# A change to a kernel

A Trainium2 kernel in raw Bass. Each change is traced through the code before it is run; then its result is given, and at the end why.

## The inputs

From the reference program:

~~~python
D_MODEL = 1024
BATCH = 1
SEQ = 256
DEPTH = 2
GRID_W = 64
ROPE_THETA = 10000.0
BLK = 128
N_BRANCH = 4
HEAD_DIM = 64
BRANCH_W = 512
LN_EPS = 1e-5
NEG_INF = -1e30
SWA_HEADS = 8
SWA_KV_HEADS = 2
SWA_WINDOW = 128
MLA_HEADS = 8
MLA_Q_RANK = 384
MLA_KV_RANK = 256
MLA_NOPE = 64
MLA_ROPE = 32
MLA_V = 64
DIFF_HEADS = 4
DIFF_QK = 64
DIFF_V = 128
NAT_HEADS = 8
NAT_KR_MAX = 8
NAT_KC = 16
PEER_HEADS = 8
PEER_NKEYS = 128
PEER_EXPERTS = PEER_NKEYS * PEER_NKEYS
PEER_DKEY = 256
PEER_TOPK = 16
PEER_TOK_BLK = 128
DN_ALPHA = (2 * DEPTH) ** 0.25
DN_BETA = (8 * DEPTH) ** -0.25
IN_WIDTHS = (
    SWA_HEADS * HEAD_DIM, SWA_KV_HEADS * HEAD_DIM, SWA_KV_HEADS * HEAD_DIM,
    MLA_Q_RANK, MLA_KV_RANK, MLA_ROPE,
    DIFF_HEADS * 2 * DIFF_QK, DIFF_HEADS * 2 * DIFF_QK, DIFF_HEADS * DIFF_V,
    NAT_HEADS * HEAD_DIM, NAT_HEADS * HEAD_DIM, NAT_HEADS * HEAD_DIM,
)
IN_SPLITS = tuple(int(v) for v in np.cumsum(IN_WIDTHS)[:-1])
D_IN = int(sum(IN_WIDTHS))
D_FF = 2816
def setup_inputs(seed=0):
    out = dict(first_inputs(seed))
    for name, value in second_inputs(seed + 1).items():
        if name != "x":
            out[name + "_2"] = value
    return out
def setup_inputs(seed=0):
    import zlib
    import numpy as np
    out = dict(_drawn_inputs(seed))
    spreads = {}
    factors = {'ada_b': 4.914,
     'swa_sink': 8.0,
     'mla_q_norm': 8.0,
     'mla_q_up': 7.953,
     'mla_kv_norm': 8.0,
     'mla_kv_up': 3.57,
     'diff_lambda_q1': 8.0,
     'diff_lambda_k1': 8.0,
     'diff_lambda_q2': 8.0,
     'diff_lambda_k2': 8.0,
     'diff_subln': 8.0,
     'nat_rpb': 8.0,
     'w_gate': 2.84,
     'ada_b_2': 3.763,
     'norm_mix_2': 8.0,
     'norm_ffn_2': 6.911,
     'gdn_norm_2': 8.0,
     'pool_scale_2': 2.851,
     'att_q_norm_2': 8.0,
     'att_k_norm_2': 8.0,
     'ffn_conv_b_2': 24.926}
    for name, (base, spread) in spreads.items():
        noise = np.random.default_rng([zlib.crc32(name.encode()), seed]).standard_normal(out[name].shape)
        drawn = base * np.exp(spread * noise) if base else spread * noise
        out[name] = jnp.asarray(drawn.astype(out[name].dtype))
    for name, factor in factors.items():
        out[name] = (out[name] * factor).astype(out[name].dtype)
    return out
~~~

## The kernel

This version passes the check below. Parts that the changes do not touch are left out, as marked.

~~~python
import itertools
import math
from contextlib import ExitStack, contextmanager
import concourse.bass as bass
from concourse import mybir
F32 = mybir.dt.float32
U32 = mybir.dt.uint32
FR = mybir.dt.float32r
ACT = mybir.ActivationFunctionType
ALU = mybir.AluOpType
AX = mybir.AxisListType
REDUCE = bass.bass_isa.ReduceOp
P = 128
# ... lines 14 to 29 left out
EARLY, LATE = 20, 6
NKEYS = 128
class Chain:
    def __init__(self, engine, sem, base=0):
        self.engine, self.sem, self.base, self.n = engine, sem, base, 0
# ... lines 35 to 41 left out
    def sb(self, name, shape, dt=F32):
        return self.stack.enter_context(self.nc.sbuf_tensor(f"{self.name}_{name}", shape, dt))
# ... lines 44 to 49 left out
def runs_of(sems):
# ... lines 51 to 53 left out
    return [range(first, last + 1) for first, last in zip(firsts, lasts)]
# ... lines 55 to 82 left out
        self.memory, self.at = memory, 0
# ... lines 84 to 89 left out
class Parts:
# ... lines 91 to 93 left out
    def write_hi(self, act, at, value):
        return act.activation(self.hi[at], value, ACT.Copy)
    def write_lo(self, dve, at, value):
        return dve.tensor_tensor(self.lo[at], value, self.hi[at].bitcast(F32), ALU.subtract)
# ... lines 98 to 104 left out
class Pieces:
    K = 4
# ... lines 107 to 142 left out
        at = bass.ds(col, self.CW)
# ... lines 144 to 174 left out
class TurnedNorm:
# ... lines 176 to 198 left out
    def turn_rows(self, pe):
        pe.wait_ge(self.row_in, 16)
        pe.transpose(self.ps[:, 0, 0, 0:2 * KD], self.rows[:], self.g.ident[0:2 * KD, 0:2 * KD]).then_inc(self.row_turned, 1)
    def turn(self, pe, b, after_columns=True):
        if after_columns:
            pe.wait_ge(self.cols_done, 1)
        for h in range(2):
            pe.wait_ge(self.u_done[b], h + 1 if b else 1)
            for k in range(h * 4, h * 4 + 4):
                mm = pe.transpose(self.ps[:, b, k], self.u[:, b, k * P:(k + 1) * P], self.g.ident[:])
# ... lines 209 to 241 left out
    def second_rows(self, dve, link):
        dve.wait_ge(self.root_done, 2)
        link(dve.reciprocal(self.rstd[:, 1], self.sd[:, 1]))
        for h in range(2):
# ... lines 246 to 248 left out
            else:
                ins = dve.tensor_scalar(self.u[:, 1, at], self.x[:, 1, at], self.mv[:, 1, 0:1], self.rstd[:, 1],
                                        ALU.subtract, ALU.mult)
# ... lines 252 to 275 left out
def first_norm(nc, name, g, consts, c_all, x_in, ada_w, ada_b, x, uP, memory, ahead):
    WIDE, HK, UNITS = 512, KD // 2, 2 * D // 512
    ON_VECTOR, ON_TENSOR = (0, 1), (2, 3)
    with stage(nc, name) as s:
        c16 = s.sb("c16", [P, 2, KD])
        room = Room(memory[0])
        wide = [Room(memory[1]).tile(KD, WIDE), s.sb("wide", [P, KD, WIDE])[:], room.tile(KD, WIDE), room.tile(KD, WIDE)]
# ... lines 283 to 297 left out
        with nc.Block() as block:
            @block.sync
            def _(sync):
                def load_wide(v, h):
                    at = slice(h * HK, (h + 1) * HK)
                    sync.dma_start(wide[v][:, at], w[:, at, v * WIDE:(v + 1) * WIDE]).then_inc(wide_in[v][h], 16)
# ... lines 304 to 314 left out
            def _(pe):
                def row_products(j, h):
                    v = ON_TENSOR[j]
                    pe.wait_ge(wide_in[v][h], 16)
                    for k in range(h * HK, (h + 1) * HK):
                        mm = pe.matmul(ps_r[0:1, j], g.silu[:, 0, k:k + 1], wide[v][:, k], start=k == 0, stop=k == KD - 1)
# ... lines 321 to 336 left out
                pe.transpose(ps_c[:, 2 * KD:4 * KD], bias[:], g.ident[0:2 * KD, 0:2 * KD]).then_inc(bias_turned, 1)
# ... lines 338 to 350 left out
            def _(act):
                act.dma_start(g.ident[:], consts[0]).then_inc(ident_in, 16)
# ... lines 353 to 359 left out
                for j in range(2):
                    act.wait_ge(row_summed, j + 1)
                    act.activation(row[:, j], ps_r[0:1, j], ACT.Copy).then_inc(row_done, 1)
# ... lines 363 to 367 left out
            def _(dve):
                link = Chain(dve, link_v)
                def add_up(j):
                    v, h = divmod(j, 2)
                    dve.wait_ge(wide_in[v][h], 16)
                    for k in range(h * HK, (h + 1) * HK):
                        scalar = g.silu[:, 0, k:k + 1]
                        if k == 0:
                            link(dve.tensor_scalar(acc[:, v], wide[v][:, k], scalar, None, ALU.mult))
                        else:
                            link(dve.scalar_tensor_tensor(out=acc[:, v], in0=wide[v][:, k], scalar=scalar, in1=acc[:, v],
# ... lines 379 to 402 left out
def turn_in(pe, ps, src, chunks, ident, ready, turned, first=0):
    bank = first
    for b in range(TB):
        pe.wait_ge(ready, b + 1)
        for c0 in range(0, chunks, 4):
            for c in range(c0, min(c0 + 4, chunks)):
                mm = pe.transpose(ps[:, bank, (c - c0) * P:(c - c0 + 1) * P], src[:, b, c * P:(c + 1) * P], ident[:])
            mm.then_inc(turned, 1)
            bank += 1
def turn_out(act, ps, dst, chunk0, chunks, turned, done=None, first=0):
    bank = first
    for b in range(TB):
        for c0 in range(0, chunks, 4):
            n = min(4, chunks - c0)
            act.wait_ge(turned, bank - first + 1)
            ins = act.activation(dst[:, chunk0 + c0:chunk0 + c0 + n, b * P:(b + 1) * P],
                                 ps[:, bank, 0:n * P].rearrange("p (c t) -> p c t", c=n), ACT.Copy)
# ... lines 420 to 434 left out
def project_and_prepare(nc, name, g, xP, pre, proj, scratch, qsw, q_gain, kv_gain, q_up, kv_up, mq, mkv, kcat, rope64, rope32):
    NW, HALVES, CHUNKS = IN_W, 2, len(IN_ORDER)
# ... lines 437 to 440 left out
    with stage(nc, name) as s:
# ... lines 442 to 459 left out
        with nc.Block() as block:
# ... lines 461 to 474 left out
            def _(pe):
# ... lines 476 to 488 left out
                for n in range(CHUNKS):
# ... lines 490 to 499 left out
                    if n == 4:
                        turn_in(pe, ps_h, cn, CH, g.ident, cn_done, turned)
# ... lines 502 to 507 left out
            def _(act):
                def copy_out(n):
                    at = IN_ORDER[n] * NW
                    act.wait_ge(pieces.used, n * HALVES + (HALVES + 2))
                    act.activation(proj[:, :, at:at + NW], ps[:, n % 2, :, 0:NW], ACT.Copy).then_inc(copied, 1)
                def ups_out(b):
                    for bank, (dst, width) in enumerate(((mq, QW), (mq, QW), (mkv, KVW), (mkv, KVW))):
                        h = bank % 2
                        act.wait_ge(mm_done, 4 * b + bank + 1)
                        act.activation(dst[:, b, h * width:(h + 1) * width], ps_h[:, bank, 0:width], ACT.Copy).then_inc(up_done, 1)
# ... lines 518 to 620 left out
def attend(nc, name, g, proj, qsw, mq, mkv, kcat, out, masks, nat_rows, sink_row, lams_rows, lam_init, subln_row, outP, then_load):
# ... lines 622 to 655 left out
    with stage(nc, name) as s:
# ... lines 657 to 667 left out
        qkT = s.sb("qkT", [P, 2, 2, 2 * T])
# ... lines 669 to 698 left out
        with nc.Block() as block:
# ... lines 700 to 724 left out
            def _(pe):
                def turn(i, j):
                    kind, h = STEPS[i]
                    rows = MLA_QK if kind == "mla" else P
                    if j < blocks(kind):
# ... lines 730 to 734 left out
                        for b in range(TB):
                            q, k = sources(kind, h, b)[j]
                            pe.transpose(ps_t[0:rows, b * P:(b + 1) * P], q, g.ident[:])
                            mm = pe.transpose(ps_t[0:rows, T + b * P:T + (b + 1) * P], k, g.ident[:])
                        mm.then_inc(turned, 1)
                def scores(i):
# ... lines 741 to 744 left out
                    for hh in range(2):
                        for b in range(TB):
                            if kind == "mla":
                                q, k = qkT[0:MLA_QK, i % 2, hh, b * P:(b + 1) * P], qkT[0:MLA_QK, i % 2, hh, T:2 * T]
                            else:
                                q = qkT[hh * 64:(hh + 1) * 64, i % 2, 0, b * P:(b + 1) * P]
                                k = qkT[hh * 64:(hh + 1) * 64, i % 2, 0, T:2 * T]
                            mm = pe.matmul(ps_s[:, i % 2, 2 * hh + b], q, k, start=True, stop=True)
                    mm.then_inc(qk_done, 1)
                def turn_probs(i):
# ... lines 755 to 758 left out
                    for t in range(4):
                        for kb in range(TB):
                            mm = pe.transpose(ps_p[:, (2 * t + kb) * P:(2 * t + kb + 1) * P],
                                              prob[:, i % 2, t, kb * P:(kb + 1) * P], g.ident[:])
# ... lines 763 to 775 left out
                def late_turn(i):
# ... lines 777 to 785 left out
                    for c in range(4):
                        mm = pe.transpose(ps_t[:, c * P:(c + 1) * P], out[:, b, at + c * P:at + (c + 1) * P], g.ident[:])
# ... lines 788 to 803 left out
                for b in range(TB):
                    for c in range(4):
                        mm = pe.transpose(ps_s[:, b, :, :].rearrange("p a b -> p (a b)")[:, c * P:(c + 1) * P],
                                          out[:, b, at + c * P:at + (c + 1) * P], g.ident[:])
                    mm.then_inc(final_turned, 1)
            @block.scalar
            def _(act):
                def turn_copy(i):
# ... lines 812 to 815 left out
                    for j in range(blocks(kind)):
                        act.wait_ge(turned, turned_before[i] + j + 1)
                        act.activation(qkT[0:rows, i % 2, j], ps_t[0:rows], ACT.Copy).then_inc(qkT_done, 1)
# ... lines 819 to 835 left out
                def probs_copy(i):
# ... lines 837 to 839 left out
                    act.activation(pT[:, i % 2, HALF:], ps_p[:, HALF:], ACT.Copy).then_inc(pT_act_done, 1)
# ... lines 841 to 867 left out
            def _(dve):
# ... lines 869 to 875 left out
                def lambda_rest():
                    dve.wait_ge(lam_exp, 1)
                    link(dve.tensor_tensor(nlam[:], lexp[:, 1:2], lexp[:, 0:1], ALU.subtract))
                    link(dve.tensor_tensor(nlam[:], nlam[:], linit[:, 0:1], ALU.subtract))
                    link(dve.tensor_scalar(subln[:], subln[:], linit[:, 1:2], None, ALU.mult))
                def maxima(i):
# ... lines 882 to 902 left out
                    else:
                        link(dve.tensor_reduce(mx[:, i % 2], ps_s[:, i % 2], AX.X, ALU.max))
# ... lines 905 to 926 left out
                def norm_diff():
                    dve.wait_ge(out_done, PER_KIND)
                    dout = out[:, :, BR["diff"]:BR["diff"] + 512]
                    for b in range(TB):
                        link(dve.tensor_tensor(dsq, dout[:, b], dout[:, b], ALU.mult))
                        link(dve.tensor_reduce(dss[:, b], dsq.rearrange("p (h e) -> p h e", h=4), AX.X, ALU.add))
# ... lines 933 to 969 left out
class MergeWeights(Ahead):
    NW, PER = 512, 3
# ... lines 972 to 1032 left out
def merge_branches(nc, name, uP, oP, pre, merged, mod, then_load):
    NW, NB = MergeWeights.NW, 4
# ... lines 1035 to 1135 left out
class Residual:
# ... lines 1137 to 1155 left out
        at = slice(h * 512, (h + 1) * 512)
# ... lines 1157 to 1160 left out
        link(dve.scalar_tensor_tensor(out=r, in0=self.x[:, b, at], scalar=DN_ALPHA, in1=r, op0=ALU.mult, op1=ALU.add))
# ... lines 1162 to 1165 left out
    def centre(self, dve, link, b):
        dve.wait_ge(self.rows_in, 16 if self.held else 32)
        link(dve.scalar_tensor_tensor(out=self.r[:, b], in0=self.r[:, b], scalar=self.mv[:, b, 0:1], in1=self.g[:],
                                      op0=ALU.subtract, op1=ALU.mult))
# ... lines 1170 to 1172 left out
        link(dve.scalar_tensor_tensor(out=self.x[:, b], in0=self.r[:, b], scalar=self.sd[:, b], in1=self.b[:],
                                      op0=ALU.mult, op1=ALU.add))
# ... lines 1175 to 1183 left out
        at = slice(h * 512, (h + 1) * 512)
# ... lines 1185 to 1191 left out
def turn_project_norm(nc, name, g, src, pre, x, gate_row, ln_rows, row, gain_cols, uP, uT, ahead, room=None, spare=None, parts_too=True):
    NW, NQ = 512, 4
    with stage(nc, name) as s:
# ... lines 1195 to 1201 left out
        parts = [parts_of(q) for q in range(NQ)]
# ... lines 1203 to 1210 left out
        with nc.Block() as block:
# ... lines 1212 to 1218 left out
            def _(pe):
                for b in range(TB):
                    for h in range(2):
                        for c in range(4 * h, 4 * h + 4):
                            mm = pe.transpose(ps_t[:, b, h, (c - 4 * h) * P:(c - 4 * h + 1) * P], src[:, b, c * P:(c + 1) * P], g.ident[:])
                        mm.then_inc(turned, 1)
                for b in range(TB):
# ... lines 1226 to 1228 left out
                    for q in range(NQ):
# ... lines 1230 to 1240 left out
                stay_awake(pe, y[:, 0, 0:T], g.ident[:], x[:, 0, 0:T], 2)
            @block.scalar
            def _(act):
# ... lines 1244 to 1255 left out
                for q in range(1, NQ):
# ... lines 1257 to 1272 left out
            def _(dve):
# ... lines 1274 to 1290 left out
                for q in range(1, NQ):
# ... lines 1292 to 1313 left out
def choose_and_gate(nc, name, g, uT, uP, pre, keys, slotT, us, kept, table, room, then_load):
    H, K = PEER_H, TOPK
    RING = pre.slots
    GRP, ON_ACT, GROUPS = 4, 2, T // 4
    WIDE, NARROW = 4, 4
# ... lines 1319 to 1322 left out
    with stage(nc, name) as s:
# ... lines 1324 to 1362 left out
        with nc.Block() as block:
# ... lines 1364 to 1379 left out
            def _(pe):
# ... lines 1381 to 1406 left out
                def turn_slots(b):
                    pe.wait_ge(slots_done, b + 1)
                    for j in range(3):
                        mm = pe.transpose(ps[:, b, j * P:(j + 1) * P], slots[:, b, j], g.ident[:])
# ... lines 1411 to 1435 left out
            def _(act):
                def scores_out(n):
# ... lines 1438 to 1440 left out
                    act.activation(scores[:, n % 2], ps_s[:, n % 2, 0:TB * NKEYS].rearrange("p (b n) -> p b n", b=TB),
                                   ACT.Copy).then_inc(sc_done, 1)
# ... lines 1443 to 1448 left out
                def slots_out(b):
                    act.wait_ge(turned, b + 1)
                    act.activation(slotT[:, :, b * P:(b + 1) * P], ps[:, b, 0:3 * P].rearrange("p (c t) -> p c t", c=3),
                                   ACT.Copy).then_inc(slots_kept, 1)
# ... lines 1453 to 1466 left out
                def gates_out(n):
                    act.wait_ge(gates_done, n + 1)
                    act.activation(table[:, :, n * GRP:(n + 1) * GRP], ps_g[:, n % 2].rearrange("p (t i) -> p i t", t=GRP),
                                   ACT.Copy).then_inc(gates_kept, 1)
                for at in u_halves:
                    uP.write_hi(act, at, uT[at]).then_inc(uP_hi, 1)
                for n in range(PEER_G):
# ... lines 1474 to 1476 left out
                    act.activation(qT[:, n % 2], ps_q[:, n % 2, 0:T], ACT.Copy).then_inc(qT_done, 1)
# ... lines 1478 to 1497 left out
            def _(dve):
# ... lines 1499 to 1524 left out
                for b in range(TB):
                    link(dve.tensor_copy(sub_f[:], sub_i[:, b]))
                    pair = sub[:, b].rearrange("p (h two) k -> p h two k", two=2)
                    wide = cand[:, :, 0:WIDE * K].rearrange("p h (i j) -> p h i j", i=WIDE)
                    narrow = cand[:, :, WIDE * K:].rearrange("p h (i j) -> p h i j", j=NARROW)
                    dve.tensor_tensor(wide, pair[:, :, 0, 0:WIDE].unsqueeze(3).to_broadcast([P, H, WIDE, K]),
# ... lines 1531 to 1534 left out
                    dve.tensor_tensor(e[:], top[:], top[:, :, 0:1].to_broadcast([P, H, K]), ALU.subtract).then_inc(shifted, 1)
# ... lines 1536 to 1540 left out
                    link(dve.scalar_tensor_tensor(out=half_f[:, 0], in0=pos_f[:, 2], scalar=float(WIDE * K // NARROW - WIDE), in1=pos_f[:, 1],
                                                  op0=ALU.subtract, op1=ALU.max))
                    link(dve.tensor_scalar(edge[:], half_f[:, 0], float(NARROW), float(WIDE * (K - NARROW)), ALU.mult, ALU.add))
                    link(dve.scalar_tensor_tensor(out=place[:], in0=half_f[:, 0], scalar=float(K), in1=edge[:], op0=ALU.mult, op1=ALU.min))
                    link(dve.tensor_tensor(half_f[:, 1], pos_f[:, 0], place[:], ALU.subtract))
                    fpair = ranked[:].rearrange("p (h two) k -> p h two k", two=2)
                    for j in range(2):
                        dve.tensor_tensor(hit[:, j], fpair[:, :, j].unsqueeze(2).to_broadcast([P, H, K, K]),
                                          half_f[:, j].unsqueeze(3).to_broadcast([P, H, K, K]), ALU.subtract).then_inc(apart, 1)
                    dve.wait_ge(exp_done, b + 1)
                    link(dve.tensor_reduce(tot[:], e[:], AX.X, ALU.add))
# ... lines 1552 to 1554 left out
                    for j in range(2):
                        dve.wait_ge(apart_abs, 2 * b + j + 1)
                        ins = dve.tensor_reduce(slots[:, b, j], hit[:, j].rearrange("p h k m -> p (h k) m"), AX.X, ALU.min)
# ... lines 1558 to 1571 left out
def experts(nc, name, uP, table, kept, sources, pre_v, y, silu, ada, mods, spread, gate_row, gain_row):
# ... lines 1573 to 1578 left out
    with stage(nc, name) as s:
# ... lines 1580 to 1591 left out
        def v_users(n, c):
            last = n - 2 if n < EARLY - 1 else n - 1
            return 0 if last < 0 else 2 * last + c + 1
# ... lines 1595 to 1619 left out
        with nc.Block() as block:
# ... lines 1621 to 1690 left out
            def _(act):
# ... lines 1692 to 1696 left out
                def early(n):
                    act.wait_ge(pre_v.loaded[n % RING], (n // RING + 1) * 16)
                    for c in range(2):
                        act.wait_ge(v_used, 2 + v_users(n, c))
                        act.activation(v_part(n, c)[0], pre_v.tiles[n % RING][0][:, c * 512:(c + 1) * 512], ACT.Copy).then_inc(v_hi, 1)
# ... lines 1702 to 1735 left out
            def _(dve):
# ... lines 1737 to 1741 left out
                def early(n):
# ... lines 1743 to 1746 left out
                    for c in range(2):
                        hi, lo = v_part(n, c)
                        dve.wait_ge(v_hi, n * 2 + (c + 1))
                        dve.tensor_tensor(lo, pre_v.tiles[n % RING][0][:, c * 512:(c + 1) * 512], hi.bitcast(F32), ALU.subtract).then_inc(v_split, 1)
# ... lines 1751 to 1776 left out
def residual_norm_turn(nc, name, g, x, y, kept, gate_row, ln_rows, row, gain_cols, uP, uT, ahead):
    with stage(nc, name) as s:
# ... lines 1779 to 1784 left out
        with nc.Block() as block:
# ... lines 1786 to 1792 left out
            def _(pe):
# ... lines 1794 to 1796 left out
                stay_awake(pe, y[:, 0, 0:T], g.ident[:], x[:, 0, 0:T], 2)
# ... lines 1798 to 1828 left out
GDN_H, GDN_D = 4, 128
NPROB = GDN_H * TB
# ... lines 1831 to 1842 left out
def delta_inputs(nc, name, g, hT, uP, pre, pre_z, small, pool, zp, qkT, vT, rates, spread, out, ahead):
# ... lines 1844 to 1846 left out
    with stage(nc, name) as s:
# ... lines 1848 to 1872 left out
        with nc.Block() as block:
# ... lines 1874 to 1883 left out
            def _(pe):
# ... lines 1885 to 1917 left out
                for b in range(TB):
                    mm = pe.transpose(ps_ba[:, BA_T + b * 8:BA_T + (b + 1) * 8], ba8[:, b * P:(b + 1) * P],
                                      g.ident[0:2 * GDN_H, 0:2 * GDN_H])
# ... lines 1921 to 1951 left out
            def _(act):
                link = Chain(act, link_a)
                def raw_out(n):
# ... lines 1955 to 1957 left out
                    act.activation(raw[:, n % 2, PAD:], ps_x[:, n % 2, 0:T], ACT.Copy).then_inc(raw_done, 1)
# ... lines 1959 to 1973 left out
                act.activation(ba8[:], ps_ba[0:2 * GDN_H, 0:T], ACT.Copy).then_inc(ba_kept, 1)
# ... lines 1975 to 1977 left out
                link(act.activation(ba[:], ps_ba[:, BA_T:BA_T + 16].rearrange("p (b h) -> p b h", b=TB), ACT.Copy))
# ... lines 1979 to 2003 left out
                act.activation(zp[:, :, 512:], ps_z[:], ACT.Copy).then_inc(zpool_kept, 1)
                act.wait_ge(pk_done, 1)
                act.activation(pooled[:], ps_n[:], ACT.Copy).then_inc(pooled_done, 1)
                act.wait_ge(z_done, 4)
                act.activation(zp[:, :, 0:512], ps_x[:], ACT.Copy)
            @block.vector
            def _(dve):
# ... lines 2011 to 2016 left out
                                                       in1=conv[:, n], op0=ALU.mult, op1=ALU.add)
                        if j < PAD - 1:
                            link(ins)
                    ins.then_inc(conv_done, 1)
                def z_lo(i):
                    dve.wait_ge(pre_z.loaded[Z_ORDER[i]], 16)
                    dve.wait_ge(hi_done, i + 1)
                    zw[i % 2].write_lo(dve, slice(None), pre_z.tiles[Z_ORDER[i]][0][:]).then_inc(lo_done, 1)
                def one_over(at):
                    link(dve.reciprocal(sq[:, at], sq[:, at]))
                link(dve.memset(raw[:, :, 0:PAD], 0.0))
                dve.memset(eps[:], RMS_EPS)
                dve.memset(ones[:], 1.0).then_inc(set_up, 1)
                dve.wait_ge(small.loaded, small.all)
                convolve(0)
                convolve(1)
                dve.wait_ge(ba_out, 1)
                link(dve.tensor_tensor(pos[:], ba[:, :, GDN_H:], dtb[:].unsqueeze(1).to_broadcast([P, TB, GDN_H]), ALU.add))
                link(dve.tensor_scalar(absa[:], pos[:], -1.0, None, ALU.mult))
                dve.tensor_tensor(absa[:], absa[:], pos[:], ALU.max).then_inc(a_done, 1)
                link(dve.tensor_scalar(pos[:], pos[:], 0.0, None, ALU.max))
                convolve(2)
                dve.wait_ge(sp_done, 1)
                link(dve.tensor_tensor(pos[:], pos[:], absa[:], ALU.add))
                link(dve.tensor_tensor(decay[:], pos[:], alog[:].unsqueeze(1).to_broadcast([P, TB, GDN_H]), ALU.mult))
                link(dve.tensor_scalar(decay[:], decay[:], -1.0, None, ALU.mult))
                dve.sem_inc(g_done, 1)
                convolve(3)
                dve.tensor_copy(spread[:, 0], rates[:, 0].unsqueeze(2).to_broadcast([P, NPROB, P]))
                convolve(4)
                dve.tensor_copy(spread[:, 1], decay[:].rearrange("p b h -> p (b h)").unsqueeze(2).to_broadcast([P, NPROB, P]))
                convolve(5)
                z_lo(0)
                convolve(6)
                dve.wait_ge(gc_done, 1)
                dve.tensor_copy(rates[:, 1], ps_ba[:, GC:GC + NPROB])
                dve.tensor_scalar(rates[:, 2], ps_ba[:, GC:GC + NPROB], -1.0, None, ALU.mult)
                convolve(7)
                z_lo(1)
                for n in range(8, QKV_TILES):
                    convolve(n)
                dve.wait_ge(root_done, 1)
                one_over(slice(0, 4))
                dve.scalar_tensor_tensor(out=qkT[:, 0:4], in0=sq[:, 0:4], scalar=float(GDN_D) ** -0.5, in1=conv[:, 0:4],
                                         op0=ALU.mult, op1=ALU.mult)
                z_lo(2)
                dve.wait_ge(root_done, 2)
                one_over(slice(4, 6))
                z_lo(3)
                one_over(slice(6, 8))
                dve.tensor_tensor(qkT[:, 4:8], sq[:, 4:8], conv[:, 4:8], ALU.mult)
                dve.wait_ge(pool.loaded, pool.all)
                dve.wait_ge(py_done, 1)
                dve.tensor_tensor(out[:, :, 512:1024], ps_z[:], pool["pscale"][:].unsqueeze(1).to_broadcast([P, TB, 512]), ALU.mult)
def delta_rule(nc, name, g, qkT, vT, rates, spread, rows, zp, pool, out, ahead):
    NQ, LEVELS, HQ = NPROB, 7, NPROB // 2
    with stage(nc, name) as s:
        def wide(n):
            return s.sb(n, [P, NQ, P])
# ... lines 2076 to 2083 stand in the diff
        pA, pB, pC, pD = (s.ps(n, [P, NQ, P]) for n in ("pA", "pB", "pC", "pD"))
        osb, osq = M1, M2
        tA, tB, tC, tD = s.sem("tA"), s.sem("tB"), s.sem("tC"), s.sem("tD")
        fA, fB, fC, fD = s.sem("fA"), s.sem("fB"), s.sem("fC"), s.sem("fD")
        link_v, link_a = s.sem("link_v"), s.sem("link_a")
        ein_done, ET_done, LT_done, L_done = s.sem("ein_done"), s.sem("ET_done"), s.sem("LT_done"), s.sem("L_done")
        cols_done, eg_done, masked = s.sem("cols_done"), s.sem("eg_done"), s.sem("masked")
        X_done, XT_done, sides_done, it_done = s.sem("X_done"), s.sem("XT_done"), s.sem("sides_done"), s.sem("it_done")
        S_done, w_done, vn_done, o_done = s.sem("S_done"), s.sem("w_done"), s.sem("vn_done"), s.sem("o_done")
        osq_done, oss_done, oroot_done = s.sem("osq_done"), s.sem("oss_done"), s.sem("oroot_done")
# ... lines 2094 to 2101 stand in the diff
            return 3 + 2 * (j - 1) + (h + 1)
        def level_tD(j, h):
            return 2 + 2 * (j - 1) + (h + 1)
        def bc(col):
            return col.unsqueeze(2).to_broadcast([P, col.shape[1], P])
        def all_of(m, n):
            return m.unsqueeze(1).to_broadcast([P, n, P])
        with nc.Block() as block:
            @block.sync
            def _(sync):
                for first in ahead:
                    first(sync)
            @block.tensor
            def _(pe):
                def half_of(h):
                    return range(h * HQ, (h + 1) * HQ)
                pe.wait_ge(rows.loaded, rows.all)
                for p, c, h in probs:
                    mm = pe.matmul(pC[:, p], spread[:, 1, p], tri_sb[:], start=True, stop=True)
                mm.then_inc(tC, 1)
                for p, c, h in probs:
                    mm = pe.matmul(pD[:, p], spread[:, 0, p], g.ident[:], start=True, stop=True)
                mm.then_inc(tD, 1)
                for p, c, h in probs:
                    k = qkT[:, 4 + h, c * P:(c + 1) * P]
                    mm = pe.matmul(pA[:, p], k, k, start=True, stop=True)
                mm.then_inc(tA, 1)
                for p, c, h in probs:
                    mm = pe.transpose(pB[:, p], vT[:, h, c * P:(c + 1) * P], g.ident[:])
                mm.then_inc(tB, 1)
                pe.wait_ge(fD, 1)
                for p, c, h in probs:
                    mm = pe.transpose(pD[:, p], qkT[:, 4 + h, c * P:(c + 1) * P], g.ident[:])
                mm.then_inc(tD, 1)
                pe.wait_ge(fC, 3)
                for h in range(2):
                    pe.wait_ge(LT_done, h + 1)
# ... lines 2139 to 2180 stand in the diff
                        mm = pe.matmul(pA[:, p], XT[:, p], vtok[:, p], start=True, stop=True)
                    mm.then_inc(tA, 1)
                for h in range(GDN_H):
                    mm = pe.matmul(pB[:, GDN_H + h], ktok[:, GDN_H + h], XT[:, GDN_H + h], start=True, stop=True)
                mm.then_inc(tB, 1)
                pe.wait_ge(vn_done, 1)
                pe.wait_ge(it_done, 1)
                for h in range(GDN_H):
                    mm = pe.matmul(pC[:, h], kdec[:, h], vtok[:, h], start=True, stop=True)
                mm.then_inc(tC, 1)
                for h in range(GDN_H):
                    mm = pe.matmul(pB[:, h], IT[:, h], vtok[:, h], start=True, stop=True)
                mm.then_inc(o_done, 1)
                pe.wait_ge(S_done, 1)
                pe.wait_ge(w_done, 1)
                for h in range(GDN_H):
                    mm = pe.matmul(pD[:, h], wT[:, h], S1[:, h], start=True, stop=True)
                mm.then_inc(tD, 1)
                pe.wait_ge(vn_done, 3)
                for h in range(GDN_H):
                    pe.matmul(pB[:, GDN_H + h], qg[:, h], S1[:, h], start=True, stop=False)
                    mm = pe.matmul(pB[:, GDN_H + h], IT[:, GDN_H + h], vtok[:, GDN_H + h], start=False, stop=True)
                mm.then_inc(o_done, 1)
# ... lines 2204 to 2217 stand in the diff
            @block.scalar
            def _(act):
                link = Chain(act, link_a)
                for h, at in enumerate(halves):
                    act.wait_ge(ein_done, h + 1)
                    for p in range(at.start, at.stop):
                        ins = act.activation(ET[:, p], ET[:, p], ACT.Exp, bias=rates[:, 2, p:p + 1])
                    ins.then_inc(ET_done, 1)
                act.wait_ge(fC, 2)
                act.activation(qg[:], pC[:, GDN_H:], ACT.Exp).then_inc(fC, 1)
                act.wait_ge(tB, 1)
                act.activation(vtok[:], pB[:], ACT.Copy).then_inc(fB, 2)
                act.wait_ge(cols_done, 1)
                act.activation(kds[:], kds[:], ACT.Exp)
                act.activation(egc[:], rates[:, 1], ACT.Exp).then_inc(eg_done, 1)
# ... lines 2233 to 2247 stand in the diff
                act.activation(wT[:], pB[:, GDN_H:], ACT.Copy).then_inc(w_done, 1)
                act.wait_ge(tC, level_tC(LEVELS - 2, 1) + 2)
                act.activation(S1[:], pC[:, 0:GDN_H], ACT.Copy).then_inc(S_done, 1)
                for h, at in enumerate(halves):
                    act.wait_ge(o_done, h + 1)
                    act.activation(osq[:, at], pB[:, at], ACT.Square).then_inc(osq_done, 1)
                    act.wait_ge(oss_done, h + 1)
                    act.activation(oss[:, at], oss[:, at], ACT.Sqrt).then_inc(oroot_done, 1)
            @block.vector
            def _(dve):
                link = Chain(dve, link_v)
                dve.wait_ge(rows.loaded, rows.all)
                dve.wait_ge(tC, 1)
                for at in halves:
                    dve.tensor_tensor(ET[:, at], pC[:, at], all_of(mask[:, 0], HQ), ALU.subtract).then_inc(ein_done, 1)
                link(dve.tensor_copy(glast[:], pC[:, :, P - 1:P].rearrange("p q a -> p (q a)")))
                dve.sem_inc(fC, 2)
                dve.tensor_tensor(kds[:], glast[:], rates[:, 1], ALU.subtract).then_inc(cols_done, 1)
                dve.wait_ge(tD, 1)
                dve.tensor_copy(brep[:], pD[:]).then_inc(fD, 1)
                dve.wait_ge(fD, 1)
                dve.wait_ge(tA, 1)
                for h, at in enumerate(halves):
                    dve.wait_ge(ET_done, h + 1)
                    link(dve.tensor_tensor(LT[:, at], pA[:, at], ET[:, at], ALU.mult))
# ... lines 2273 to 2297 stand in the diff
                        dve.wait_ge(eg_done, 1)
                        dve.wait_ge(fD, 2)
                        link(dve.tensor_tensor(begc[:], egc[:], rates[:, 0], ALU.mult))
                        dve.tensor_tensor(kdec[:], ktok[:, 0:GDN_H], bc(kds[:, 0:GDN_H]), ALU.mult).then_inc(sides_done, 1)
                    elif j == 2:
                        dve.wait_ge(fB, 2)
                        dve.tensor_tensor(vtok[:], vtok[:], bc(rates[:, 0]), ALU.mult).then_inc(sides_done, 1)
                    elif j == 3:
                        dve.tensor_tensor(ktok[:, GDN_H:], ktok[:, GDN_H:], bc(begc[:, GDN_H:]), ALU.mult).then_inc(sides_done, 1)
# ... lines 2307 to 2314 stand in the diff
                dve.tensor_tensor(vtok[:, GDN_H:], vtok[:, GDN_H:], pD[:, 0:GDN_H], ALU.subtract).then_inc(vn_done, 1)
                for h, at in enumerate(halves):
                    dve.wait_ge(o_done, h + 1)
                    dve.wait_ge(osq_done, h + 1)
                    link(dve.tensor_reduce(oss[:, at], osq[:, at], AX.X, ALU.add))
                    dve.tensor_scalar(oss[:, at], oss[:, at], 1.0 / GDN_D, RMS_EPS, ALU.mult, ALU.add).then_inc(oss_done, 1)
                dve.wait_ge(zg_done, 1)
                for h, at in enumerate(halves):
                    dve.wait_ge(oroot_done, h + 1)
                    link(dve.reciprocal(oss[:, at], oss[:, at]))
                    link(dve.tensor_tensor(osb[:, at], pB[:, at], bc(oss[:, at]), ALU.mult))
                    dve.tensor_tensor(out[:, h, 0:512].rearrange("p (q e) -> p q e", q=GDN_H), osb[:, at], zs[:, at], ALU.mult)
ATT_G, ATT_H, ATT_D = 3, 8, 128
SPAN = 3 * P
def project_qkv(nc, name, xP, pre, dst, ss, squares):
    NW, HALVES = 512, 2
    CHUNKS = 3 * ATT_G * D // NW
    HEADS = NW // P
    NORMED = [n for n in range(CHUNKS) if n % 6 < 4]
    with stage(nc, name) as s:
        pieces = Pieces(s, pre, "piece", NW)
        ps = s.ps("ps", [P, 2, TB, NW])
        copied, squared, summed, link_v = s.sem("copied"), s.sem("squared"), s.sem("summed"), s.sem("link_v")
        mean_done, root_done = s.sem("mean_done"), s.sem("root_done")
        flat = ss[:].rearrange("p b g h -> p (b g h)")
        with nc.Block() as block:
            @block.sync
            def _(sync):
                for q in range(pre.slots, CHUNKS * HALVES):
                    sync.wait_ge(pieces.split, q - (pre.slots - 1))
                    pre.load(sync, divmod(q, HALVES), q % pre.slots, pre.sources)
            @block.tensor
            def _(pe):
                pe.sem_inc(pieces.used, 2)
                stay_awake(pe, ps[:, 1, 0, 0:T], xP.hi[:, 0, 0:P], xP.hi[:, 0], 20)
                for n in range(CHUNKS):
                    if n >= 2:
                        pe.wait_ge(copied, n - 1)
                        pe.wait_ge(squared, sum(1 for m in NORMED if m <= n - 2))
                    for h in range(HALVES):
                        pe.wait_ge(pieces.split, n * HALVES + (h + 1))
                        for b in range(TB):
                            for k in range(Pieces.K):
                                kk = h * Pieces.K + k
                                mm = split_matmul(pe, ps[:, n % 2, b], xP, (slice(None), kk, slice(b * P, (b + 1) * P)),
                                                  pieces.parts[h], (slice(None), k), kk == 0, kk == KD - 1)
                        mm.then_inc(pieces.used, 1)
            @block.scalar
            def _(act):
                def out_and_square(n):
                    act.wait_ge(pieces.used, n * HALVES + (HALVES + 2))
                    act.activation(dst[:, :, n * NW:(n + 1) * NW], ps[:, n % 2], ACT.Copy).then_inc(copied, 1)
                    if n in NORMED:
                        j = NORMED.index(n)
                        if j >= 2:
                            act.wait_ge(summed, j - 1)
                        act.activation(squares[:, j % 2].rearrange("p (b c) -> p b c", b=TB), ps[:, n % 2], ACT.Square).then_inc(squared, 1)
                for n in range(CHUNKS):
                    for h in range(HALVES):
# ... lines 2374 to 2382 left out
            def _(dve):
                link = Chain(dve, link_v)
                def add_squares(n):
# ... lines 2386 to 2388 left out
                    dve.tensor_reduce(ss[:, :, gr, head:head + HEADS], squares[:, j % 2].rearrange("p (b h e) -> p b h e", b=TB, e=P),
                                      AX.X, ALU.add).then_inc(summed, 1)
# ... lines 2391 to 2409 left out
def dilated_attention(nc, name, g, proj, ss, q_norm, k_norm, bias_d, slope_row, out, ahead):
# ... lines 2411 to 2413 left out
    with stage(nc, name) as s:
# ... lines 2415 to 2419 left out
        qkT = s.sb("qkT", [P, 2, ATT_G, 2 * T])
# ... lines 2421 to 2443 left out
        with nc.Block() as block:
# ... lines 2445 to 2460 left out
            def _(pe):
                def turn(i, gr):
# ... lines 2463 to 2465 left out
                    for b in range(TB):
                        pe.transpose(ps_t[:, b * P:(b + 1) * P], proj[:, b, qcol(gr, i):qcol(gr, i) + P], g.ident[:])
                        mm = pe.transpose(ps_t[:, T + b * P:T + (b + 1) * P], proj[:, b, kcol(gr, i):kcol(gr, i) + P], g.ident[:])
                    mm.then_inc(turned, 1)
                def scores(i):
# ... lines 2471 to 2473 left out
                    for gr in range(ATT_G):
                        pe.matmul(ps_s[:, gr, 0:P], qkT[:, i % 2, gr, 0:P], qkT[:, i % 2, gr, T:T + P], start=True, stop=True)
                        mm = pe.matmul(ps_s[:, gr, P:SPAN], qkT[:, i % 2, gr, P:T], qkT[:, i % 2, gr, T:2 * T], start=True, stop=True)
                    mm.then_inc(qk_done, 1)
                def turn_probs(i):
# ... lines 2479 to 2481 left out
                    for gr in range(ATT_G):
                        for j in range(3):
                            mm = pe.transpose(ps_p[:, 3 * gr + j], prob[:, i % 2, gr, j * P:(j + 1) * P], g.ident[:])
# ... lines 2485 to 2509 left out
            def _(act):
                act.wait_ge(gain_done, 1)
                for i in range(NS + EXPS):
                    if i < NS:
                        if i >= 2:
                            act.wait_ge(qk_done, i - 1)
                        for gr in range(ATT_G):
                            act.wait_ge(turned, ATT_G * i + gr + 1)
                            act.activation(qkT[:, i % 2, gr, 0:T], ps_t[:, 0:T], ACT.Copy)
                            act.activation(qkT[:, i % 2, gr, T:2 * T], ps_t[:, T:2 * T], ACT.Copy, scale=kgain[:]).then_inc(qkT_done, 1)
# ... lines 2520 to 2564 left out
FF_TILES, FF_TAPS = 22, 3
def conv_ffn(nc, name, g, hP, pre, pre_d, taps_d, bias_d, x, gate_row, following=None):
# ... lines 2567 to 2571 left out
    with stage(nc, name) as s:
# ... lines 2573 to 2612 left out
        with nc.Block() as block:
# ... lines 2614 to 2634 left out
            def _(pe):
# ... lines 2636 to 2645 left out
                def add_down(n, slot, loads):
                    first, last = (isinstance(n, int) and n == at for at in (0, FF_TILES - 1))
                    pe.wait_ge(hid_split, n + 3)
                    for c in range(2):
                        pe.wait_ge(down_split, n * 2 + (c + 1))
                        for b in range(TB):
                            mm = split_matmul(pe, y[:, b, c * HALF:(c + 1) * HALF], hidP[slot % 2],
                                              (ALL, slice(b * P, (b + 1) * P)), downP[c], ALL, first, last, skip=True)
                        mm.then_inc(down_used, 1)
                schedule(pe, [(project_up, 0), (add_down, 2)])
                if norm:
# ... lines 2657 to 2659 left out
                    stay_awake(pe, y[:, 0, 0:T], g.ident[:], x[:, 0, 0:T], 2)
            @block.scalar
            def _(act):
# ... lines 2663 to 2682 left out
                def copy_raw(n, slot, loads):
                    act.wait_ge(up_used, n * 2 + 3)
                    act.wait_ge(cv_done, n + 1)
                    act.activation(raw[:, slot % 2, PAD:], ps_u[:, 0, slot % 2, 0:T], ACT.Copy).then_inc(raw_done, 1)
# ... lines 2687 to 2828 left out
def even_mixer(nc, g, a, x, uP, start, gate_row, following):
    with ExitStack() as stack:
        out = stack.enter_context(nc.sbuf_tensor("even_out", [P, TB, D], F32))
        out_w = out_weights(nc, stack, "even_proj", a["ev_w_out_2"][0])
        with ExitStack() as inner:
# ... lines 2834 to 2836 left out
            qkT = tile("qkT", [P, 2 * GDN_H, T])
# ... lines 2838 to 2840 left out
            rows = Rows(nc, inner, "delta_rows", {"tri": ([P, P], a["k_tri"]), "mask": ([P, 15, P], a["k_gdn"]),
# ... lines 2842 to 2844 left out
            with ExitStack() as early:
# ... lines 2846 to 2853 left out
                delta_inputs(nc, "delta_in", g, uT, uP, qkv, pre, small, pool, zp, qkT, vT, rates, spread, out, [rows.first])
            delta_rule(nc, "delta", g, qkT, vT, rates, spread, rows, zp, pool, out, [out_w.first])
# ... lines 2856 to 2868 left out
def two_blocks(nc, a, out):
# ... lines 2870 to 2872 left out
    with ExitStack() as stack:
        def sb(name, shape):
            return stack.enter_context(nc.sbuf_tensor(name, shape, F32))
        g.ident = sb("ident", [P, P])
# ... lines 2877 to 2975 left out
def laid_out(v):
# ... lines 2977 to 2992 left out
    wide = np.zeros(rpb.shape[:2] + (7, 127), rpb.dtype)
    wide[..., 48:79] = rpb[:, :, 4:11]
    o["nat_rpb"] = np.stack([wide[..., 63 - j:127 - j] for j in range(64)], axis=3)
# ... lines 2996 to 3019 left out
~~~

## The check

Each version is built for the chip and then run in the instruction-level simulator with its race detector on. The run must end, and the outputs must be finite and agree with the reference within bounds. A version can fail by a data race, a semaphore race, a deadlock, NaN or inf, wrong values, a read of memory that it has not written, or a refusal by the build. The simulator fills memory that was never written with NaN and refuses most reads of bytes that still belong to an earlier tile.

## Change 1, to the kernel above

~~~diff
--- before.py
+++ after.py
@@ -2076,8 +2076,8 @@
         s.sems += [rows.loaded, pool.loaded]
         tri_sb, mask, gain = rows["tri"], rows["mask"], rows["gain"]
         ktok, vtok, ET, brep, LT, L, IT = (wide(n) for n in ("ktok", "vtok", "ET", "brep", "LT", "L", "IT"))
-        X, XT, M1, M2, zs = (wide(n) for n in ("X", "XT", "M1", "M2", "zs"))
-        C, CT = s.sb("C", [P, 2, NQ, P]), s.sb("CT", [P, 2, NQ, P])
+        X, XT, M1, M2, zs, CT = (wide(n) for n in ("X", "XT", "M1", "M2", "zs", "CT"))
+        C = s.sb("C", [P, 2, NQ, P])
         wT, S1, qg, kdec = (s.sb(n, [P, GDN_H, P]) for n in ("wT", "S1", "qg", "kdec"))
         glast, kds, egc, begc = (s.sb(n, [P, NQ]) for n in ("glast", "kds", "egc", "begc"))
         oss = s.sb("oss", [P, NQ])
@@ -2094,8 +2094,6 @@
         z_done, zg_done = s.sem("z_done"), s.sem("zg_done")
         probs = [(c * GDN_H + h, c, h) for c in range(TB) for h in range(GDN_H)]
         halves = [slice(0, HQ), slice(HQ, NQ)]
-        def level_tA(j, h):
-            return 1 + 2 * (j - 1) + (h + 1)
         def level_tB(j, h):
             return 1 + 2 * (j - 1) + (h + 1)
         def level_tC(j, h):
@@ -2139,42 +2137,41 @@
                     for p in half_of(h):
                         mm = pe.transpose(pC[:, p], LT[:, p], g.ident[:])
                     mm.then_inc(tC, 1)
+                def turn_inverse(j, h):
+                    pe.wait_ge(XT_done, 2 * j + (h + 1))
+                    if j >= 2:
+                        pe.wait_ge(X_done, 2 * (j - 1) + (h + 1))
+                    for p in half_of(h):
+                        mm = pe.transpose(pC[:, p], XT[:, p], g.ident[:])
+                    mm.then_inc(tC, 1)
                 for j in range(1, LEVELS):
                     last = j == LEVELS - 1
+                    pe.wait_ge(masked, j)
+                    if j == 2:
+                        pe.wait_ge(L_done, 1)
+                        pe.wait_ge(masked, 2)
                     for h in range(2):
-                        if not last:
-                            pe.wait_ge(masked, 2 * j - 1)
-                            pe.wait_ge(X_done, 2 * (j - 1) + (h + 1))
-                            pe.wait_ge(fA, 2 if j == 1 else 2 + 2 * (j - 2) + (h + 1))
-                            for p in half_of(h):
-                                mm = pe.matmul(pA[:, p], CT[:, j % 2, p], X[:, p], start=True, stop=True)
-                            mm.then_inc(tA, 1)
-                        pe.wait_ge(masked, 2 * j - 1 if last else 2 * j)
                         pe.wait_ge(XT_done, 2 * (j - 1) + (h + 1))
                         pe.wait_ge(fB, 2 if j == 1 else 2 + 2 * (j - 2) + (h + 1))
                         for p in half_of(h):
                             mm = pe.matmul(pB[:, p], C[:, j % 2, p], XT[:, p], start=True, stop=True)
                         mm.then_inc(tB, 1)
+                        if j >= 2:
+                            turn_inverse(j - 1, h)
                     if j == 1:
-                        pe.wait_ge(L_done, 1)
                         pe.wait_ge(fD, 2)
-                    if last:
-                        pe.wait_ge(X_done, 2 * j)
-                        for p, c, h in probs:
-                            mm = pe.matmul(pC[:, p], qkT[:, 4 + h, c * P:(c + 1) * P], qkT[:, h, c * P:(c + 1) * P], start=True, stop=True)
-                        mm.then_inc(tC, 1)
                     for h in range(2):
-                        if not last:
-                            pe.wait_ge(fA, 2 + 2 * (j - 1) + (h + 1))
-                            for p in half_of(h):
-                                mm = pe.matmul(pC[:, p], XT[:, p], M1[:, p], start=True, stop=True)
-                            mm.then_inc(tC, 1)
+                        pe.wait_ge(X_done, 2 * (j - 1) + (h + 1))
                         pe.wait_ge(fB, 2 + 2 * (j - 1) + (h + 1))
                         for p in half_of(h):
                             mm = pe.matmul(pD[:, p], X[:, p], M2[:, p], start=True, stop=True)
                         mm.then_inc(tD, 1)
+                    if last:
+                        for p, c, h in probs:
+                            mm = pe.matmul(pC[:, p], qkT[:, 4 + h, c * P:(c + 1) * P], qkT[:, h, c * P:(c + 1) * P], start=True, stop=True)
+                        mm.then_inc(tC, 1)
                 pe.wait_ge(sides_done, 4)
-                pe.wait_ge(fA, 2 + 2 * (LEVELS - 2))
+                pe.wait_ge(fA, 2)
                 for h in range(2):
                     pe.wait_ge(XT_done, 2 * (LEVELS - 1) + (h + 1))
                     for p in half_of(h):
@@ -2204,14 +2201,12 @@
             @block.gpsimd
             def _(gps):
                 gps.wait_ge(L_done, 1)
-                gps.wait_ge(masked, 2)
+                gps.wait_ge(masked, 1)
                 gps.wait_ge(X_done, 2)
                 gps.wait_ge(XT_done, 2)
                 for j in range(2, LEVELS):
                     if j >= 3:
                         gps.wait_ge(tB, level_tB(j - 2, 1))
-                    if j < LEVELS - 1:
-                        gps.tensor_tensor(CT[:, j % 2], LT[:], all_of(mask[:, 1 + j], NQ), ALU.mult).then_inc(masked, 1)
                     gps.tensor_tensor(C[:, j % 2], L[:], all_of(mask[:, 1 + LEVELS + j], NQ), ALU.mult).then_inc(masked, 1)
                 gps.wait_ge(z_done, 1)
                 gps.tensor_tensor(zs[:], zs[:], all_of(gain[:], NQ), ALU.mult).then_inc(zg_done, 1)
@@ -2233,15 +2228,15 @@
                 act.wait_ge(tD, 2)
                 act.activation(ktok[:], pD[:], ACT.Copy).then_inc(fD, 1)
                 act.wait_ge(tC, 3)
-                act.wait_ge(masked, 2)
+                act.wait_ge(masked, 1)
                 act.activation(L[:], pC[:], ACT.Copy).then_inc(L_done, 1)
                 for j in range(1, LEVELS):
                     for h, at in enumerate(halves):
-                        if j < LEVELS - 1:
-                            act.wait_ge(tA, level_tA(j, h))
-                            act.activation(M1[:, at], pA[:, at], ACT.Copy).then_inc(fA, 1)
                         act.wait_ge(tB, level_tB(j, h))
                         act.activation(M2[:, at], pB[:, at], ACT.Copy).then_inc(fB, 1)
+                        if j >= 2:
+                            act.wait_ge(tC, level_tC(j - 1, h))
+                            act.activation(X[:, at], pC[:, at], ACT.Copy).then_inc(X_done, 1)
                     if j == 3:
                         act.activation(zs[:].rearrange("p (b h) e -> p b (h e)", b=TB), zp[:, :, 0:512], ACT.Silu).then_inc(z_done, 1)
                 act.wait_ge(tB, level_tB(LEVELS - 1, 1) + 1)
@@ -2273,25 +2268,15 @@
                     dve.sem_inc(fA, 1)
                     dve.tensor_tensor(LT[:, at], LT[:, at], brep[:, at], ALU.mult).then_inc(LT_done, 1)
                 dve.wait_ge(LT_done, 2)
-                link(dve.tensor_tensor(CT[:, 0], LT[:], all_of(mask[:, 1], NQ), ALU.mult))
-                dve.tensor_tensor(XT[:], all_of(g.ident[:], NQ), CT[:, 0], ALU.subtract).then_inc(XT_done, 2)
+                link(dve.tensor_tensor(CT[:], LT[:], all_of(mask[:, 1], NQ), ALU.mult))
+                dve.tensor_tensor(XT[:], all_of(g.ident[:], NQ), CT[:], ALU.subtract).then_inc(XT_done, 2)
                 dve.wait_ge(tC, 3)
+                dve.tensor_tensor(C[:, 1], pC[:], all_of(mask[:, 2 + LEVELS], NQ), ALU.mult).then_inc(masked, 1)
                 link(dve.tensor_tensor(C[:, 0], pC[:], all_of(mask[:, 1 + LEVELS], NQ), ALU.mult))
                 dve.tensor_tensor(X[:], all_of(g.ident[:], NQ), C[:, 0], ALU.subtract).then_inc(X_done, 2)
-                dve.tensor_tensor(CT[:, 1], LT[:], all_of(mask[:, 2], NQ), ALU.mult).then_inc(masked, 1)
-                dve.tensor_tensor(C[:, 1], pC[:], all_of(mask[:, 2 + LEVELS], NQ), ALU.mult).then_inc(masked, 1)
-                dve.wait_ge(masked, 2)
                 for j in range(1, LEVELS):
-                    last = j == LEVELS - 1
-                    if last:
-                        dve.wait_ge(tC, level_tC(LEVELS - 2, 1) + 1)
-                        dve.tensor_tensor(IT[:], pC[:], ET[:], ALU.mult).then_inc(it_done, 1)
                     for h, at in enumerate(halves):
                         dve.wait_ge(tD, level_tD(j, h))
-                        if not last:
-                            dve.wait_ge(tC, level_tC(j, h))
-                            dve.wait_ge(X_done, 2 * (j - 1) + (h + 1))
-                            dve.tensor_tensor(X[:, at], X[:, at], pC[:, at], ALU.subtract).then_inc(X_done, 1)
                         dve.wait_ge(XT_done, 2 * (j - 1) + (h + 1))
                         dve.tensor_tensor(XT[:, at], XT[:, at], pD[:, at], ALU.subtract).then_inc(XT_done, 1)
                     if j == 1:
@@ -2307,8 +2292,10 @@
                     elif j == 4:
                         dve.wait_ge(fC, 3)
                         dve.tensor_tensor(qg[:], qg[:], qkT[:, 0:GDN_H, P:], ALU.mult).then_inc(sides_done, 1)
+                dve.wait_ge(tC, level_tC(LEVELS - 2, 1) + 1)
+                dve.tensor_tensor(IT[:], pC[:], ET[:], ALU.mult).then_inc(it_done, 1)
                 for h, at in enumerate(halves):
-                    dve.wait_ge(tA, level_tA(LEVELS - 2, 1) + (h + 1))
+                    dve.wait_ge(tA, 1 + (h + 1))
                     dve.tensor_copy(vtok[:, at], pA[:, at]).then_inc(vn_done, 1)
                 dve.wait_ge(tD, level_tD(LEVELS - 1, 1) + 1)
                 dve.wait_ge(vn_done, 2)
~~~

### Trace

1. Hunks in order.
   - Tiles: CT shrinks from [P,2,NQ,P] to [P,NQ,P].
   - `level_tA` goes.
   - PE: the CT·X and XT·M1 products go. `turn_inverse` transposes XT into pC, and the qk product moves behind the last pD products. The fA and masked counts change.
   - GpSimd: the CT masks go, and the wait on masked becomes 1.
   - ACT: the wait before L becomes masked 1. The M1 copies go, and copies pC→X are added.
   - DVE: C[:,1] now comes before C[:,0] and X. The X subtraction goes, IT moves behind the loop, and the vtok waits become constants.

2. Names and operands. `level_tA` had uses in ACT and in the DVE tail, and both are rewritten. CT is now used only as `CT[:]` on DVE. M1 remains as `osb`, written by DVE at the end before it is read. The new transposes take SBUF XT and ident into fp32 PSUM, and the new ACT copies go from PSUM to SBUF; both are legal. Space falls by 4 KiB per partition. Mask indices reach 1+7+6 = 14 of 15.

3. tC by hand. The opening product gives 1 and the two LT transposes give 2 and 3. `turn_inverse(1,0)` and `(1,1)` at level 2 give 4 and 5, and `level_tC(1,h)` = 4, 5. Middle trip: turn 3 at level 4 gives 8 and 9, as the formula says. Last: turn 5 at level 6 gives 12 and 13. The qk product gives 14, the value in `level_tC(LEVELS - 2, 1) + 1`. The kdec product gives 15, which is ACT's `+ 2`. The counts close.

4. X_done. DVE gives 2, and ACT at levels 2 to 6 adds two each, for 12. PE at level j waits for `2 * (j - 1) + (h + 1)`: 1, 2 at level 1; 3, 4 at level 2; 11, 12 at level 6. ACT's first increment needs tC 4, which PE issues after it has waited for X_done 2 at level 1, so the two incrementing engines are ordered.

5. XT_done. DVE gives 2 and then two a level, up to 14. `turn_inverse(j-1,h)` waits for 2(j-1)+(h+1), the same value that the pB product just waited for. The final wait is 13, 14. DVE rewrites XT half h only after tD of that level, and the Trainium skill states that MATMULs start and complete in program order, so the earlier readers on PE are finished. X is protected the same way: ACT overwrites half h after a turn that PE issued behind the previous level's pD product.

6. masked. DVE gives 1 for C[:,1], and GpSimd gives 2 to 6 for levels 2 to 6. PE waits for j, so level 1 needs 1 and level 6 needs 6. GpSimd begins behind `gps.wait_ge(masked, 1)`, hence no mixed increment below 2. Its reuse of C[:,0] at j = 2 waits for X_done 2, behind the DVE subtraction that read it. At j = 3 it reuses C[:,1] behind tB 3, the last level-1 reader. This closes.

7. fA, fB, tA. Only the two `dve.sem_inc(fA, 1)` remain, and PE waits for 2. tA is 1, then 2 and 3 from the vtok products, and DVE waits for `1 + (h + 1)` = 2, 3. fB is 2 from vtok, then two a level from M2. At level 1 PE wants 2 and then 3, 4; at level 6 it wants 11, 12 and then 13, 14, with 14 the total. These agree.

8. Could PE and ACT block each other? At level 2, half 0, PE writes pB and turns into pC, then goes to half 1 without needing that X copy. ACT copies M2 half 0, then X half 0, then half 1. PE then waits for X_done 3 and fB 5. At level 3 the turn waits for X_done 3, already met. After the last level PE issues qk before `sides_done`. DVE finishes its sides at levels 1 to 4 and then IT at tC 14, and PE asks for `it_done` later. No cycle appears.

9. PSUM writes to pC. Each half of pC is 4·128·4 = 2048 bytes, one bank. The first turn comes behind L_done 1 and X_done 2, so the old readers are gone. Later turns of half h wait for the X copy of the previous turn. The qk product waits for X_done 12, and kdec waits for it_done. PE's writes are ordered against every read.

10. Reads of pC against each other remain, around L. ACT has:
   `act.wait_ge(tC, 3)`
   `act.wait_ge(masked, 1)`
   `act.activation(L[:], pC[:], ACT.Copy)`
   DVE has, after tC 3:
   `dve.tensor_tensor(C[:, 1], pC[:], ...).then_inc(masked, 1)`
   `link(dve.tensor_tensor(C[:, 0], pC[:], ...))`
   Question: does masked 1 cover both DVE reads of pC? Before the change C[:,0] came first, and L waited for masked 2, the increment on C[:,1], the second read. Now the one increment sits on the first read, and C[:,0] reads both pC banks afterwards.

11. Does another ACT wait cover it? The waits just before L are tD 2 (ktok), tC 3 and masked 1. tD 2 comes from the qkT transposes, which follow fD 1 from brep, well before C. Nothing among them is posted after C[:,0]. The next signal that implies C[:,0] is done is X_done, and ACT does not wait for it. So L and C[:,0] are unordered, both over all 128 partitions and both banks of pC.

12. Do they meet in time? C[:,0] has no wait of its own between itself and C[:,1], so it starts about when masked reaches 1. ACT is released by that same increment. Each operation streams 1024 elements per partition, so overlap is nearly certain unless ACT is held up earlier. ACT's earlier work is vtok, the exponentials and ktok, whose inputs are ready before LT is finished and turned.

13. Does read against read matter? The Trainium skill on PSUM states that two engines on one bank × quadrant at once raise PSUM_COLLISION, ScalarE reads against VectorE reads included, and that readers mostly get wrong data. The passing version behaved accordingly: the masked 2 wait before L served no data need of L, since L reads only pC. Likewise `act.wait_ge(fC, 2)` before qg follows the DVE read of the last pC column.

14. Remaining pC pairs. ACT's X copies have no DVE reader beside them, because IT reads pC only after tC 14, behind X_done 12. ACT's S1 copy follows kdec, behind it_done. The pD reads are DVE's alone inside the loop after fD 2. These close.

15. Weighing. Arithmetic, counts and buffer reuse hold: X as the transpose of the updated XT is the same inverse. The one fault is step 10, a same-bank access by ACT and DVE that nothing orders, likely on the actual schedule. The doubt is whether the detector treats two reads as a conflict; the earlier waits suggest that it does. The forecast is a PSUM bank conflict between L and C[:,0].

Verdict before the run: it fails with a data race (chance of passing: 22 in 100).

### Result

The version failed with a data race.

~~~text
PsumBankConflict: PSUM bank conflict (core 0): Activation READ(delta_pC) and the earlier DVE READ(delta_pC) both use PSUM bank 4, partitions 0-31, and nothing orders them: the earlier instruction is DVE instruction #4134 and engine Activation is only synchronized with DVE instructions through #4133.
Prior Instruction I-22162 : DVE TensorTensor out=[dt.float32@delta_C_set:[[2048, 128], [1, 1024]]] in=[dt.float32@delta_pC_set:[[1024, 128], [1, 1024]], dt.float32@delta_rows_mask_set+1024:[[1920, 128], [0, 8], [1, 128]]] op=AluOpType.mult  update:S[delta_link_v]++1
Current Instruction I-22074 : ACT Activation wait:S[delta_masked]>=1 out=[dt.float32@delta_L_set:[[1024, 128], [1, 1024]]] in=[dt.float32@delta_pC_set:[[1024, 128], [1, 1024]], 0, 1, 0] func=ActivationFunctionType.Copy  update:S[delta_L_done]++1
~~~

## Trying a fix

Step 10 found it: DVE #4134 (I-22162, mask offset 1024 = 8·128) is the `C[:, 0]` read; `masked` 1 orders ACT's `L` only through #4133, `C[:, 1]`. With the increment on the last DVE read of `pC`, `masked` 1 covers both reads; swapping the two lines restores that without a new wait.

~~~diff
--- before.py
+++ after.py
@@ -2272,6 +2272,6 @@
                 dve.tensor_tensor(XT[:], all_of(g.ident[:], NQ), CT[:], ALU.subtract).then_inc(XT_done, 2)
                 dve.wait_ge(tC, 3)
+                link(dve.tensor_tensor(C[:, 0], pC[:], all_of(mask[:, 1 + LEVELS], NQ), ALU.mult))
                 dve.tensor_tensor(C[:, 1], pC[:], all_of(mask[:, 2 + LEVELS], NQ), ALU.mult).then_inc(masked, 1)
-                link(dve.tensor_tensor(C[:, 0], pC[:], all_of(mask[:, 1 + LEVELS], NQ), ALU.mult))
                 dve.tensor_tensor(X[:], all_of(g.ident[:], NQ), C[:, 0], ALU.subtract).then_inc(X_done, 2)
                 for j in range(1, LEVELS):
~~~

After the swap, `masked` 1 follows both DVE reads of `pC`, so `L` starts behind them. `X` still follows the linked write of `C[:, 0]`. No count or space total changes, and no wait is added that could deadlock. The next DVE read of `pC` is `IT`, at `tC` 14, behind every `X` copy. The remaining risk is a second fault hidden in the new transposes or in left-out lines; the recount of the printed counters shows none. Chance of passing: 90 in 100.

The patched version passed the check.

The pass bears out the forecast: `masked` 1 now orders `L` behind both DVE reads of `pC`, though the patched version was not run on a chip. The patch cures the fault. It takes back the change's new order of the two products: `C[:, 1]` no longer comes first, and PE's level 1 wait for `masked` 1 now also covers `C[:, 0]`. `X` follows both products in the failing version too. The passing run shows no second fault.

## Why change 1 failed

The rule that decides the case is in the Trainium skill's PSUM page: two engines may not use one bank and quadrant at once, two reads included. Before the change, the wait for `masked` 2 covered the later of DVE's two reads.

A run on a chip could go wrong if the reads overlap: that page measured `PSUM_COLLISION`, with colliding readers mostly getting wrong data. This kernel on a chip: not run.

The trace in hindsight. The verdict on change 1 was right, and steps 10 and 11 decided it.

Step 11 has one slip: "The next signal that implies C[:,0] is done is X_done". The message shows that `C[:, 0]` itself updates `delta_link_v`; ACT does not wait on it, so the finding stands.

Step 12's "overlap is nearly certain" is a guess about timing; the message speaks only of missing order. The doubt in step 15, whether two reads count as a conflict, is settled: the checker refuses them where nothing orders them. The recounted semaphore totals hold, and the patched version leaves them as they were: `tC` 15, `X_done` 12, `XT_done` 14, `masked` 6, `fB` 14.

To carry over. When a change moves accesses to a PSUM bank, or the increments and waits around them, check that any two accesses by different engines to the same bank and 32-partition quadrant are ordered one after the other, two reads included. A wait orders an earlier access only if the increment that it counts comes at or after the end of that access.
